# A change to a kernel

A Trainium2 kernel in raw Bass. Each change is traced through the code before it is run; then its result is given, and at the end why.

## The inputs

From the reference program:

~~~python
D_MODEL = 1024
BATCH = 1
SEQ = 256
DEPTH = 1
RET_HEADS = 4
RET_DK = 128
RET_DV = 256
RET_CHUNK = 128
ROPE_BASE = 10000.0
ATT_PATTERNS = ((128, 1), (512, 4), (2048, 16))
ATT_GROUPS = 3
ATT_HEADS_PER_GROUP = 4
ATT_HEADS = ATT_GROUPS * ATT_HEADS_PER_GROUP
ATT_DH = 128
ATT_QBLOCK = 128
REL_BUCKETS = 32
REL_MAX_EXACT = REL_BUCKETS // 2
REL_MAX_DIST = 2048
N_EXPERTS = 32
TOP_K = 4
D_EXPERT = D_MODEL
SWIGLU_LIMIT = 7.0
SWIGLU_ALPHA = 1.702
MOE_BLOCK = 128
EPS = 1e-6
GN_EPS = 1e-5
RET_QK_W = RET_HEADS * RET_DK
RET_V_W = RET_HEADS * RET_DV
ATT_W = ATT_HEADS * ATT_DH
ATT_OUT_W = ATT_HEADS_PER_GROUP * ATT_DH
IN_SPLITS = (RET_QK_W, RET_QK_W, RET_V_W, RET_V_W, ATT_W, ATT_W, ATT_W, D_MODEL, D_MODEL)
IN_W = 9728
DEPTH_2 = 2
N_MIXERS = 2
HEAD_DIM = 64
N_MIX_HEADS = 12
W_MIX = N_MIX_HEADS * HEAD_DIM
N_MEM_HEADS = 4
W_MEM = N_MEM_HEADS * HEAD_DIM
N_MEM = 256
GMLP_CHUNK = 128
MOBA_BLOCK = 256
MOBA_TOPK = 3
MOBA_Q_BLOCK = 64
LN_EPS = 1e-5
def setup_inputs(seed=0):
    out = dict(first_inputs(seed))
    for name, value in second_inputs(seed + 1).items():
        if name != "x":
            out[name + "_2"] = value
    return out
def setup_inputs(seed=0):
    import zlib
    import numpy as np
    out = dict(_drawn_inputs(seed))
    spreads = {}
    factors = {'g_mix': 4.208,
     'rel_bias': 5.609,
     'g_ffn': 3.565,
     'b_router': 5.51,
     'b_mlp1': 8.0,
     'b_mlp2': 45.157,
     'g_final': 2.715,
     'a_ln_v_g_2': 89.906,
     'a_ln_v_b_2': 91.574,
     'a_b_s_2': 8.948,
     'mem_2': 2.758,
     'w_mem_kv_2': 2.694}
    for name, (base, spread) in spreads.items():
        noise = np.random.default_rng([zlib.crc32(name.encode()), seed]).standard_normal(out[name].shape)
        drawn = base * np.exp(spread * noise) if base else spread * noise
        out[name] = __import__('jax').numpy.asarray(drawn.astype(out[name].dtype))
    for name, factor in factors.items():
        out[name] = (out[name] * factor).astype(out[name].dtype)
    return out
~~~

## The kernel

This version passes the check below. Parts that the changes do not touch are left out, as marked.

~~~python
import math
from contextlib import ExitStack
import numpy as np
import concourse.bass as bass
from concourse import mybir
FP32 = mybir.dt.float32
F32R = mybir.dt.float32r
I32 = mybir.dt.int32
ALU = mybir.AluOpType
ACT = mybir.ActivationFunctionType
AX = mybir.AxisListType
P = 128
S = 256
T = S // P
D = 1024
KC = D // P
N = 512
IN_W = 9728
RH, RDK, RDV = 4, 128, 256
PATTERNS = ((128, 1), (512, 4), (2048, 16))
AG, AH, ADH = 3, 4, 128
BUCKETS, MAX_EXACT, MAX_DIST = 32, 16, 2048
E = 32
CAP = 64
ROUNDS = S // CAP
LIMIT, SWISH = 7.0, 1.702
EPS, GN_EPS, LN_EPS = 1e-6, 1e-5, 1e-5
NEG = -1.0e30
HEADS, DH = 12, 64
W_MIX, W_MEM, M_HEADS, N_MEM = HEADS * DH, 256, 4, 256
# ... lines 31 to 33 left out
ALPHA = (2.0 * DEPTH_2) ** 0.25
SLOT = 2048
RING = 12
BANKS = 8
WIDE = 256
UNIT = SLOT // 2
BUFFERS = 4
TAB = 384
TABLES = {
# ... lines 43 to 46 left out
AT, TABLE_W = {}, {}
# ... lines 48 to 53 left out
def bucket_of(dist):
    ratio = np.log(np.maximum(dist, 1).astype(np.float32) / np.float32(MAX_EXACT)) / np.float32(math.log(MAX_DIST / MAX_EXACT))
    large = np.minimum(MAX_EXACT + (ratio * np.float32(BUCKETS - MAX_EXACT)).astype(np.int32), BUCKETS - 1)
    return np.where(dist < MAX_EXACT, dist, large)
def shape_constants():
    tables = {name: np.zeros((P, w), np.float32) for name, w in TABLE_W.items()}
    def put(name, value):
        table, a, w = AT[name]
        tables[table][:, a:a + w] = np.asarray(value, np.float32).reshape(P, w)
# ... lines 63 to 91 left out
    def __init__(self, name, by, slots, units):
        self.name, self.by, self.slots, self.units = name, by, slots, units
        self.index = self.bank = self.freed = self.before = self.hi = None
        self.apart = False
class Jobs:
    def __init__(self, banks):
        self.banks, self.turn = list(banks), 0
        self.list, self.by_name, self.counts, self.last_in = [], {}, {"act": 0, "dve": 0}, {}
        self.jobs = self.highs = self.parts = 0
        self.slots, self.units, self.released, self.raw_released = [], [], {}, {}
# ... lines 102 to 109 left out
        for part in range(parts):
# ... lines 111 to 114 left out
    def rows(self, w, col, n=N):
        per = SLOT // n
        total = w.shape[0] // P
        return [self._slot("rows", w[P * k:P * min(k + per, total), col:col + n].rearrange("(k p) n -> p k n", p=P)) for k in range(0, total, per)]
    def wide(self, w, col):
        return [self._slot("wide", w[:, col:col + WIDE].rearrange("(k p) n -> p k n", p=P))]
    def raw(self, src):
        return [self._slot("raw", src)]
    def add(self, name, by, slots=(), bank=None, high=False):
        job = Job(name, by, list(slots), [u for q in slots for u in self.slots[q][2]])
        job.index = self.jobs
# ... lines 126 to 129 left out
        job.bank, job.before = bank, self.last_in.get(bank)
# ... lines 131 to 139 left out
        return job
    def pair(self, name, by, slots, apart=False):
        for t in range(T):
            self.add(f"{name}t{t}", by, slots).apart = apart
    def piece(self, name, slots):
        job = Job(name, None, list(slots), [])
        self.list.append(job)
        self.parts += 1
        self.raw_released[slots[-1]] = ("part", self.parts)
# ... lines 149 to 162 left out
    def full(self, name):
        return self.by_name[name].index + 1
# ... lines 165 to 187 left out
class Stream:
    def __init__(self, nc, sem, jobs, ring, ring_slots, high, low):
        self.nc, self.jobs, self.ring, self.ring_slots, self.high, self.low = nc, jobs, ring, ring_slots, high, low
        self.full, self.part = sem("full"), sem("part_done")
        self.freed = {"act": sem("freed_by_act"), "dve": sem("freed_by_dve")}
        self.slot_here = [sem(f"slot_here{k}") for k in range(ring_slots)]
        self.hi_ready, self.lo_ready = sem("hi_ready"), sem("lo_ready")
    def wait_tensor(self, eng, release):
        which, n = release
        eng.wait_ge(self.full if which == "full" else self.part, n)
    def wait_freed(self, eng, name):
        job = self.jobs.by_name[name]
        eng.wait_ge(self.freed[job.by], job.freed)
    def wait_here(self, eng, q):
        eng.wait_ge(self.slot_here[q % self.ring_slots], 16 * (q // self.ring_slots + 1))
    def load(self, sp, q):
        kind, src, _ = self.jobs.slots[q]
        if q >= self.ring_slots:
            old = q - self.ring_slots
            if self.jobs.slots[old][0] == "raw":
                self.wait_tensor(sp, self.jobs.raw_released[old])
            else:
                sp.wait_ge(self.lo_ready, self.jobs.slots[old][2][-1] + 1)
        k, n = src.shape[1], src.shape[2]
        at = (q % self.ring_slots) * SLOT
        sp.dma_start(self.ring[:, at:at + k * n].rearrange("p (k n) -> p k n", n=n), src).then_inc(self.slot_here[q % self.ring_slots], 16)
    def views(self, u):
        q, part, chunks, n = self.jobs.units[u]
        at = (q % self.ring_slots) * SLOT
        if self.jobs.slots[q][0] == "wide":
            raw = self.ring[:, at:at + SLOT].rearrange("p (k n) -> p k n", k=KC)[:, :, P * part:P * part + P]
            return raw, *(b[:, u % BUFFERS, :].rearrange("p (k n) -> p k n", k=KC) for b in (self.high, self.low))
        raw = self.ring[:, at + UNIT * part:at + UNIT * part + chunks * n]
        return raw, self.high[:, u % BUFFERS, 0:chunks * n], self.low[:, u % BUFFERS, 0:chunks * n]
    def split_high(self, act, u):
        raw, hi, _ = self.views(u)
        self.wait_here(act, self.jobs.units[u][0])
        if u >= BUFFERS:
            self.wait_tensor(act, self.jobs.released[u - BUFFERS])
        self.nc.scalar.copy(hi, raw).then_inc(self.hi_ready, 1)
    def split_low(self, dve, u):
        raw, hi, lo = self.views(u)
        dve.wait_ge(self.hi_ready, u + 1)
        self.nc.vector.tensor_tensor(lo, raw, hi.bitcast(FP32), ALU.subtract).then_inc(self.lo_ready, 1)
    def start(self, pe, job):
        if job.before is not None:
            pe.wait_ge(self.freed[job.before.by], job.before.freed)
# ... lines 235 to 260 left out
    def transposed(self, pe, job, bank, xh, xl):
        for a, u in enumerate(job.units):
            pe.wait_ge(self.lo_ready, u + 1)
            for k in range(KC):
                out = bank[:, S * a:S * a + S]
                hi, lo = (b[:, u % BUFFERS, P * k:P * k + P] for b in (self.high, self.low))
                self.nc.tensor.matmul(out, hi, xh[:, k, :], start=k == 0, stop=False)
                self.nc.tensor.matmul(out, hi, xl[:, k, :], start=False, stop=False)
                last = self.nc.tensor.matmul(out, lo, xh[:, k, :], start=False, stop=k == KC - 1)
            last.then_inc(self.full if u == job.units[-1] else self.part, 1)
class Chain:
    def __init__(self, eng, sem):
        self.eng, self.sem, self.n = eng, sem, 0
    def __call__(self, ins):
        self.n += 1
        ins.then_inc(self.sem, 1)
        self.eng.wait_ge(self.sem, self.n)
    def mark(self, ins):
        self.n += 1
        ins.then_inc(self.sem, 1)
    def sync(self):
        self.eng.wait_ge(self.sem, self.n)
def free(tile, at, *shape):
    w = int(np.prod(shape))
    v = tile[:, at:at + w]
    if len(shape) == 1:
        return v
    names = "abcd"[:len(shape)]
    return v.rearrange("p (%s) -> p %s" % (" ".join(names), " ".join(names)), **{n: s for n, s in zip(names[1:], shape[1:])})
def const(M, name, *shape):
    table, a, w = AT[name]
    return free(M[table], a, *(shape or (w,)))
def mixer(nc, M, A, scratch):
    x_sb, bank, small = M["x"], M["bank"], M["small"]
    ctx = ExitStack()
    RING_MIX = 4
    base = M["base"]
    arena = ctx.enter_context(nc.sbuf_tensor("mixer_arena", [P, 18944], FP32))
    M = dict(M, mixer=ctx.enter_context(nc.sbuf_tensor("mixer_consts", [P, TABLE_W["mixer"]], FP32)))
    ring = ctx.enter_context(nc.sbuf_tensor("mixer_ring", [P, RING_MIX * SLOT], FP32))
    high = ctx.enter_context(nc.sbuf_tensor("mixer_w_hi", [P, BUFFERS, UNIT], F32R))
    low = ctx.enter_context(nc.sbuf_tensor("mixer_w_lo", [P, BUFFERS, UNIT], F32R))
    xh = ctx.enter_context(nc.sbuf_tensor("mixer_x_hi", [P, 2 * KC, S], F32R))
    xl = ctx.enter_context(nc.sbuf_tensor("mixer_x_lo", [P, 2 * KC, S], F32R))
# ... lines 305 to 332 left out
    ident = const(M, "ident")
    jobs = Jobs(range(BANKS - 1))
    w_in = A["w_in"][0]
    def ada_slot(g, k):
        return jobs.raw(A["w_ada"][0, k * P:(k + 1) * P, SLOT * g:SLOT * (g + 1)].rearrange("p (k n) -> p k n", k=4))
    ada_left = [(g, k) for g in (1, 2) for k in range(KC)]
    def some_ada():
        if ada_left:
            g, k = ada_left.pop(0)
            if k < KC - 1:
                jobs.piece(f"ada{g}.{k}", ada_slot(g, k))
            else:
                jobs.add(f"ada{g}", "dve", ada_slot(g, k), bank=BANKS - 1)
# ... lines 346 to 412 left out
    with ctx:
        def sem(name):
            return ctx.enter_context(nc.semaphore("mix_" + name))
# ... lines 416 to 427 left out
        def high_places(job, b, parts=None):
            parts = xh if parts is None else parts
            name = job.name
            if name.startswith("ao"):
                h, t = units[int(name[2:])]
                return parts[:, KC + h, P * t:P * t + P], b[:, 0:P]
            t, half = (int(name[4]) // 2, int(name[4]) % 2) if name.startswith("retT") else (int(name[2]), int(name[3]))
            at = 4 * half + (KC if name.startswith("retT") else 0)
            return parts[:, at:at + 4, P * t:P * t + P], b.rearrange("p (k s) -> p k s", k=4)
        @block.sync
        def _(sp):
            sp.dma_start(c8, A["c"][0].rearrange("(k p) -> k p", p=P)).then_inc(tiny_here, 16)
            sp.dma_start(M["b12"][:, :], A["b_ada"][0].rearrange("(k n) -> k n", n=N)).then_inc(tiny_here, 16)
            for table in ("common", "mixer"):
                sp.dma_start(M[table][:, :], A["table_" + table]).then_inc(const_here, 16)
            sp.dma_start(x_sb[:, :, :], A["x"][0].rearrange("(t p) d -> p t d", p=P)).then_inc(x_here, 16)
            sp.dma_start(g_row.unsqueeze(1), A["g_mix"][0:1, :].partition_broadcast(P)).then_inc(row_here, 16)
            for q in range(len(jobs.slots)):
                stream.load(sp, q)
# ... lines 447 to 461 left out
        def _(act):
            chain = Chain(act, act_step)
            def rms_roots(src):
                for t in range(T):
                    nc.scalar.activation(hnat[:, t, :], src[:, t, :], ACT.Square, accum_out=sumsq[:, t:t + 1]).then_inc(squares_ready, 1)
                act.wait_ge(mean_ready, 1)
                nc.scalar.activation(rstd, rstd, ACT.Sqrt).then_inc(root_ready, 1)
            for what, job in jobs.sequence():
# ... lines 470 to 476 left out
                if job.hi:
                    act.wait_ge(full, job.index + 1)
                    dst, src = high_places(job, b)
                    nc.scalar.copy(dst, src).then_inc(xh_ready, 1)
                    continue
                if job.by != "act":
# ... lines 483 to 542 left out
        def _(dve):
# ... lines 544 to 557 left out
            def divide(u):
                w = P * (units[u][1] + 1)
                wait_freed(dve, f"sb{u}")
                step(nc.vector.tensor_tensor(rsum[:, u % 2:u % 2 + 1], lsum[:, u % 2, 0:1], lsum[:, u % 2, 1:2], ALU.add))
                step(nc.vector.reciprocal(rsum[:, u % 2:u % 2 + 1], rsum[:, u % 2:u % 2 + 1]))
                pr = probs[:, u % 2, :, 0:w]
                nc.vector.tensor_scalar(pr, pr, rsum[:, u % 2:u % 2 + 1], None, ALU.mult).then_inc(probs_ready, 1)
            for what, job in jobs.sequence():
# ... lines 566 to 572 left out
                if job.hi:
                    dve.wait_ge(full, job.index + 1)
                    dve.wait_ge(xh_ready, job.hi)
                    dst, src = high_places(job, b, xl)
                    nc.vector.tensor_tensor(dst, src, high_places(job, b)[0].bitcast(FP32), ALU.subtract).then_inc(freed_by_dve, 1)
                    if name[:2] == "ao" and 1 < int(name[2:]) + 1 < len(units):
                        divide(int(name[2:]) + 1)
# ... lines 580 to 602 left out
                if name.startswith("mod"):
# ... lines 604 to 606 left out
                    if n < 4:
                        dve.wait_ge(row_here, 16)
                        dst, row = gs, g_row
                    else:
                        dve.wait_ge(ffn_row_here, 16)
                        dst, row = rows_mod[:, 2, :], g_ffn_row
                    nc.vector.scalar_tensor_tensor(dst[:, half:half + N], b, 1.0, row[:, half:half + N], ALU.add, ALU.mult).then_inc(freed_by_dve, 1)
                    if n == 3:
                        dve.wait_ge(freed_by_dve, job.freed)
# ... lines 616 to 686 left out
        def _(pe):
# ... lines 688 to 690 left out
            def ada_products(b, q, k):
                stream.wait_here(pe, q)
                at = (q % RING_MIX) * SLOT
                for j in range(4):
                    last = nc.tensor.matmul(b[32 * j:32 * j + 32, :], csb[:, k, :], ring[:, at + N * j:at + N * j + N], start=k == 0, stop=False)
                return last
            for job in jobs.list:
# ... lines 698 to 710 left out
                if name == "cT":
                    last = nc.tensor.transpose(b[:, 0:KC], c8[:, :], ident[0:KC, 0:KC])
                elif name.startswith("tab"):
                    g = int(name[3:])
# ... lines 715 to 718 left out
                elif name.startswith("ada"):
                    g = int(name[3:])
                    ada_products(b, job.slots[0], KC - 1)
                    for j in range(4):
                        pick = ident[0:12, 4 * g + j:4 * g + j + 1].to_broadcast([12, 32])
                        last = nc.tensor.matmul(b[32 * j:32 * j + 32, :], pick, b12[:, :], start=False, stop=True)
                elif name.startswith("mod"):
                    n = int(name[3:])
# ... lines 727 to 729 left out
                elif name.startswith("hT") or name.startswith("mT"):
# ... lines 731 to 736 left out
                    for k in range(4):
                        last = nc.tensor.transpose(b[:, P * k:P * k + P], src[:, t, N * half + P * k:N * half + P * k + P], ident)
                elif name.startswith("rT"):
                    i, t = int(name[2]), int(name[3])
                    pe.wait_ge(rot_ready, T * i + t + 1)
                    for h in range(RH):
                        last = nc.tensor.transpose(b[:, P * h:P * h + P], rot[:, t, i, h, :], ident)
                elif name.startswith("retT"):
                    n = int(name[4])
                    pe.wait_ge(ret_ready, n // 2 + 1)
                    for k in range(4):
                        at = N * (n % 2) + P * k
                        last = nc.tensor.transpose(b[:, P * k:P * k + P], rg[:, n // 2, at:at + P], ident)
                elif name.startswith("rs"):
                    h, t = units[int(name[2:])]
# ... lines 752 to 765 left out
                elif name[:2] in ("sa", "sb"):
# ... lines 767 to 772 left out
                    for g in ((0, 1) if name[1] == "a" else (2,)):
                        out = b[:, S * (g % 2):S * (g % 2) + w]
                        nc.tensor.matmul(out, aqT[:, AH * g + h, P * t:P * t + P], akT[:, AH * g + h, 0:w], start=True, stop=False)
                        last = nc.tensor.matmul(out, anti, hankel[:, g, h, S - w:S], start=False, stop=True)
                elif name.startswith("pT"):
                    u, n = int(name[2:-1]), int(name[-1])
                    pe.wait_ge(probs_ready, u + 1)
                    for g in range(AG):
                        last = nc.tensor.transpose(b[:, P * g:P * g + P], probs[:, u % 2, g, P * n:P * n + P], ident)
                elif name.startswith("ao"):
                    u = int(name[2:])
# ... lines 784 to 806 left out
def experts(nc, M, A):
    x_sb, psum, bank, small = M["x"], M["psum"], M["bank"], M["small"]
    ctx = ExitStack()
    ring = ctx.enter_context(nc.sbuf_tensor("expert_ring", [P, RING * SLOT], FP32))
    arena = ctx.enter_context(nc.sbuf_tensor("expert_arena", [P, 10752], FP32))
    actT = ctx.enter_context(nc.sbuf_tensor("expert_hT", [P, KC, S], FP32))
    bias = ctx.enter_context(nc.sbuf_tensor("expert_bias", [P, D + N], F32R))
    own = ctx.enter_context(nc.sbuf_tensor("expert_own", [P, 2, P], F32R))
    b1, b2 = bias[:, 0:D], bias[:, D:D + N]
    hn = free(arena, 0, T, D)
    bias_raw = free(arena, 2048, D + N)
    wr = free(arena, 3584, KC, E)
    br = free(arena, 3840, E)
    pick = free(arena, 3872, T, 2, CAP)
    gated = free(arena, 4128, T, P)
    xg = free(arena, 4384, KC, 2, CAP)
    glu, sig, lin, act_out = (free(arena, 5408 + N * i, N) for i in range(4))
    aT = free(arena, 7456, 4, P)
    gatedT = free(arena, 7968, 2, T, P)
    y_sb = free(arena, 8480, N)
    zeros = free(arena, 8992, N)
    logits = free(arena, 9504, T, E)
    hit = free(arena, 9568, T, 4, E)
    weighed = free(arena, 9824, T, 4, E)
    chosen = free(arena, 10080, T, E)
    gates = free(arena, 10144, T, E)
    place = free(arena, 10208, T, E)
    rows_mod = free(M["base"], 0, 4, D)
    sumsq, rstd = small[:, 0:2], small[:, 2:4]
    top, gate4, first = free(small, 8, T, 8), free(small, 24, T, 4), free(small, 32, T, 8)
    negtop, gsum, most = small[:, 48:50], small[:, 50:52], small[:, 52:53]
    warm = small[:, 54:56]
    index, flags = M["index"], M["flags"]
    ident, ones, before = const(M, "ident"), const(M, "ones"), const(M, "before")
    halves, rows32 = const(M, "halves"), const(M, "rows32")
    numbers = const(M, "slots", ROUNDS, P)
    U, BA, BT, BY, BG = psum[:, 4 * N:6 * N], 4, 5, 6, 7
    UP, DOWN = KC, 4
    PAIRS = E // 2
    jobs = Jobs(range(BANKS))
    for t in range(T):
        for half in range(2):
            jobs.add(f"hT{t}{half}", "act" if half else "dve")
    for t in range(T):
        jobs.add(f"lg{t}", "dve")
    for t in range(T):
        jobs.add(f"pl{t}", "dve")
    jobs.add("count", "dve")
    with ctx:
        def sem(name):
            return ctx.enter_context(nc.semaphore("moe_" + name))
        full, freed_by_act, freed_by_dve = sem("full"), sem("freed_by_act"), sem("freed_by_dve")
        freed = {"act": freed_by_act, "dve": freed_by_dve}
        up_here, down_here = [sem(f"up_here{k}") for k in range(UP)], [sem(f"down_here{k}") for k in range(DOWN)]
        up_used, down_used = sem("up_used"), sem("down_used")
        row_here, bias_here = sem("row_here"), sem("bias_here")
        high_ready, bias_ready = sem("high_ready"), sem("bias_ready")
        step_sem, zero_ready = sem("dve_step"), sem("zero_ready")
        squares_ready, mean_ready, root_ready, h_ready = sem("squares_ready"), sem("mean_ready"), sem("root_ready"), sem("h_ready")
        negtop_ready, exp_ready, chosen_ready, flags_ready = sem("negtop_ready"), sem("exp_ready"), sem("chosen_ready"), sem("flags_ready")
        own_ready, gated_ready, picked, gathered, xg_ready = sem("own_ready"), sem("gated_ready"), sem("picked"), sem("gathered"), sem("xg_ready")
        glu_ready, sig_ready, a_ready, aT_full, aT_ready = sem("glu_ready"), sem("sig_ready"), sem("a_ready"), sem("aT_full"), sem("aT_ready")
        lin_ready, prod_ready = sem("lin_ready"), sem("prod_ready")
        gatedT_full, gatedT_ready, y_ready, sums_done = sem("gatedT_full"), sem("gatedT_ready"), sem("y_ready"), sem("sums_done")
        block = ctx.enter_context(nc.Block())
        def wait_freed(eng, name):
            job = jobs.by_name[name]
            eng.wait_ge(freed[job.by], job.freed)
        def further_rounds(eng, one_round):
            eng.wait_ge(flags_ready, 1)
            with eng.Fori(1, ROUNDS) as r:
                flag = eng.value_load(flags[0:1, bass.ds(r, 1)], min_val=0, max_val=1)
                with eng.If(flag == 1):
                    one_round(r)
                eng.nop()
        @block.sync
        def _(sp):
            def up_load(i, e, k, free_first):
                if free_first:
                    sp.wait_ge(up_used, (i - 1) * UP + k + 1)
                src = A["w_mlp1"][0, bass.ds(e, 1), P * k:P * (k + 1), :].rearrange("o p n -> p (o n)")
                sp.dma_start(ring[:, SLOT * k:SLOT * (k + 1)], src).then_inc(up_here[k], 16)
            def down_load(i, e, k, free_first):
                if free_first:
                    sp.wait_ge(down_used, (i - 1) * DOWN + k + 1)
                dst = ring[:, SLOT * (UP + k):SLOT * (UP + k + 1)].rearrange("p (k n) -> p k n", k=2)
                src = A["w_mlp2"][0, bass.ds(e, 1), 2 * P * k:2 * P * (k + 1), :].rearrange("o (k p) n -> p (o k) n", p=P)
                sp.dma_start(dst, src).then_inc(down_here[k], 16)
            sp.dma_start(M["later"][:, :], A["table_later"]).then_inc(row_here, 16)
            sp.dma_start(wr, A["w_router"][0].rearrange("(k p) e -> p k e", p=P)).then_inc(row_here, 16)
            sp.dma_start(br.unsqueeze(1), A["b_router"][0:1, :].partition_broadcast(P)).then_inc(row_here, 16)
            for h in range(2):
                for part in range(2):
                    r = CAP * h + E * part
                    sp.dma_start(bias_raw[r:r + E, 0:D], A["b_mlp1"][0, :, D * h:D * h + D]).then_inc(bias_here, 16)
                    sp.dma_start(bias_raw[r:r + E, D:D + N], A["b_mlp2"][0, :, N * h:N * h + N]).then_inc(bias_here, 16)
            def one_round(r):
                later = not isinstance(r, int)
                for k in range(UP):
                    up_load(r * E, 0, k, later)
                for k in range(DOWN):
                    down_load(r * E, 0, k, later)
                for k in range(UP):
                    up_load(r * E + 1, 1, k, True)
                with sp.Fori(2, E) as e:
                    for k in range(UP):
                        up_load(r * E + e, e, k, True)
                    for k in range(DOWN):
                        down_load(r * E + e - 1, e - 1, k, True)
                for k in range(DOWN):
                    down_load(r * E + E - 1, E - 1, k, True)
            one_round(0)
            further_rounds(sp, one_round)
        @block.scalar
        def _(act):
            for t in range(T):
                nc.scalar.activation(hn[:, t, :], x_sb[:, t, :], ACT.Square, accum_out=sumsq[:, t:t + 1]).then_inc(squares_ready, 1)
            act.wait_ge(mean_ready, 1)
            nc.scalar.activation(rstd, rstd, ACT.Sqrt).then_inc(root_ready, 1)
# ... lines 926 to 933 left out
            def gather_out(pairs, part):
                act.wait_ge(gathered, pairs * 2 + part + 1)
                nc.scalar.copy(xg[:, 4 * part:4 * part + 4], bank[BG].rearrange("p (k j s) -> p k j s", k=4, j=2)).then_inc(xg_ready, 1)
            def sigmoid(i):
                act.wait_ge(glu_ready, i + 1)
                nc.scalar.activation(sig, glu, ACT.Sigmoid, scale=SWISH).then_inc(sig_ready, 1)
            def y_out(i):
                act.wait_ge(down_used, (i + 1) * DOWN)
                nc.scalar.copy(y_sb, bank[BY]).then_inc(y_ready, 1)
            def aT_out(i):
                act.wait_ge(aT_full, i + 1)
                nc.scalar.copy(aT, bank[BA].rearrange("p (k s) -> p k s", k=4)).then_inc(aT_ready, 1)
            def one_round(r):
                i0 = r * E
# ... lines 948 to 969 left out
        def _(dve):
# ... lines 971 to 976 left out
            for t in range(T):
                step(nc.vector.scalar_tensor_tensor(hn[:, t, :], x_sb[:, t, :], rstd[:, t:t + 1], rows_mod[:, 2, :], ALU.mult, ALU.mult))
                nc.vector.tensor_tensor(hn[:, t, :], hn[:, t, :], rows_mod[:, 1, :], ALU.add).then_inc(h_ready, 1)
            for t in range(T):
                dve.wait_ge(full, jobs.full(f"hT{t}0"))
# ... lines 982 to 1013 left out
            for h in range(2):
                r = slice(CAP * h + E, CAP * h + 2 * E)
                nc.vector.tensor_tensor(bias[r, :], bias_raw[r, :], bias[r, :].bitcast(FP32), ALU.subtract).then_inc(bias_ready, 1)
            def choose(r, p):
                nc.vector.tensor_tensor(pick, numbers[:, bass.ds(r, 1), 0:CAP].unsqueeze(1).to_broadcast([P, T, 2, CAP]),
                                        place[:, :, bass.ds(p * 2, 2)].unsqueeze(3).to_broadcast([P, T, 2, CAP]), ALU.is_equal).then_inc(picked, 1)
            def choose_own(e, par):
                nc.vector.tensor_scalar(own[:, par, :], halves, rows32[:, bass.ds(e, 1)], None, ALU.mult).then_inc(own_ready, 1)
            def gate(r, e):
                for t in range(T):
                    nc.vector.scalar_tensor_tensor(gated[:, t, :], numbers[:, bass.ds(r, 1), :].rearrange("p o s -> p (o s)"), place[:, t, bass.ds(e, 1)],
                                                   gates[:, t, bass.ds(e, 1)].to_broadcast([P, P]), ALU.is_equal, ALU.mult).then_inc(gated_ready, 1)
            def gatedT_out(i, par):
                dve.wait_ge(gatedT_full, i + 1)
                nc.vector.tensor_copy(gatedT[:, par], bank[BT][:, 0:T * P].rearrange("p (t s) -> p t s", t=T)).then_inc(gatedT_ready, 1)
            def activate(i):
                dve.wait_ge(up_used, (i + 1) * UP)
                both = U.rearrange("p (n two) -> p n two", two=2)
                nc.vector.tensor_scalar(glu, both[:, :, 0], LIMIT, None, ALU.min).then_inc(glu_ready, 1)
                nc.vector.tensor_scalar(lin, both[:, :, 1], LIMIT, -LIMIT, ALU.min, ALU.max).then_inc(lin_ready, 1)
                dve.wait_ge(lin_ready, i + 1)
                dve.wait_ge(glu_ready, i + 1)
                nc.vector.scalar_tensor_tensor(lin, lin, 1.0, glu, ALU.add, ALU.mult).then_inc(prod_ready, 1)
                dve.wait_ge(prod_ready, i + 1)
                dve.wait_ge(sig_ready, i + 1)
                nc.vector.tensor_tensor(act_out, lin, sig, ALU.mult).then_inc(a_ready, 1)
            def one_round(r):
                i0 = r * E
                if not isinstance(r, int):
                    dve.wait_ge(gathered, r * PAIRS * 2)
                    dve.wait_ge(gatedT_full, i0)
                    dve.wait_ge(down_used, i0 * DOWN)
                choose(r, 0)
                choose_own(0, 0)
# ... lines 1048 to 1050 left out
                with dve.Fori(0, PAIRS - 1) as p:
# ... lines 1052 to 1057 left out
                    activate(i)
                    dve.wait_ge(down_used, (i - 1) * DOWN + 1)
                    choose_own(e + 1, 0)
                    gatedT_out(i, 1)
                    gate(r, e + 1)
                    activate(i + 1)
                    dve.wait_ge(down_used, i * DOWN + 1)
                    choose_own(e + 2, 1)
                i = i0 + E - 1
# ... lines 1067 to 1073 left out
        def _(pe):
            def start(name):
                job = jobs.by_name[name]
                if job.before is not None:
                    pe.wait_ge(freed[job.before.by], job.before.freed)
                return bank[job.bank]
            for t in range(T):
                pe.wait_ge(h_ready, t + 1)
                for half in range(2):
                    b = start(f"hT{t}{half}")
                    for k in range(4):
                        at = N * half + P * k
                        last = nc.tensor.transpose(b[:, P * k:P * k + P], hn[:, t, at:at + P], ident)
                    last.then_inc(full, 1)
            pe.wait_ge(row_here, 48)
            for t in range(T):
                wait_freed(pe, f"hT{t}0")
                wait_freed(pe, f"hT{t}1")
                b = start(f"lg{t}")
                for k in range(KC):
                    last = nc.tensor.matmul(b[:, 0:E], actT[:, k, P * t:P * t + P], wr[:, k, :], start=k == 0, stop=k == KC - 1)
                last.then_inc(full, 1)
            for t in range(T):
                pe.wait_ge(chosen_ready, t + 1)
                b = start(f"pl{t}")
                for j in range(t + 1):
                    last = nc.tensor.matmul(b[:, 0:E], before if j == t else ones, chosen[:, j, :], start=j == 0, stop=j == t)
                last.then_inc(full, 1)
            b = start("count")
            for j in range(T):
                last = nc.tensor.matmul(b[:, 0:E], ones, chosen[:, j, :], start=j == 0, stop=j == T - 1)
            last.then_inc(full, 1)
            wait_freed(pe, "count")
            pe.wait_ge(zero_ready, 1)
            for n in range(4):
                nc.tensor.matmul(bank[n], zeros[:, 0:P], zeros, start=True, stop=False)
            def gather(pairs, part, first_of_all=False):
                pe.wait_ge(picked, pairs + 1)
                if not first_of_all:
                    pe.wait_ge(xg_ready, pairs * 2 + part)
                for k in range(4):
                    for t in range(T):
                        at = P * (4 * part + k)
                        last = nc.tensor.matmul(bank[BG][:, P * k:P * k + P], hn[:, t, at:at + P], pick[:, t].rearrange("p j s -> p (j s)"), start=t == 0, stop=t == T - 1)
                last.then_inc(gathered, 1)
            def up(i, pairs, j):
                pe.wait_ge(own_ready, i + 1)
                for n in range(2):
                    nc.tensor.matmul(U[:, N * n:N * n + N], own[:, j, :], b1[:, N * n:N * n + N], start=True, stop=False)
                for k in range(UP):
                    if j == 0 and k % 4 == 0:
                        pe.wait_ge(xg_ready, pairs * 2 + k // 4 + 1)
                    pe.wait_ge(up_here[k], (i + 1) * 16)
                    for n in range(2):
                        for h in range(2):
                            at = SLOT * k + 2 * N * h + N * n
                            last = nc.tensor.matmul(U[CAP * h:CAP * h + CAP, N * n:N * n + N], xg[:, k, j, :], ring[:, at:at + N], start=False, stop=k == UP - 1)
                    last.then_inc(up_used, 1)
            def emptied(i):
                pe.wait_ge(aT_ready, i + 1)
                pe.wait_ge(gatedT_ready, i + 1)
            def down(i, j):
                nc.tensor.matmul(bank[BY], own[:, j, :], b2, start=True, stop=False)
                for k in range(KC):
                    if k % 2 == 0:
                        pe.wait_ge(down_here[k // 2], (i + 1) * 16)
                    for h in range(2):
                        at = SLOT * UP + D * k + N * h
                        last = nc.tensor.matmul(bank[BY][CAP * h:CAP * h + CAP, :], aT[:, k % 4, CAP * (k // 4):CAP * (k // 4) + CAP], ring[:, at:at + N], start=False, stop=k == KC - 1)
                    if k % 2:
                        last.then_inc(down_used, 1)
            def transposes(i):
                pe.wait_ge(a_ready, i + 1)
                for k in range(4):
                    last = nc.tensor.transpose(bank[BA][:, P * k:P * k + P], act_out[:, P * k:P * k + P], ident)
                last.then_inc(aT_full, 1)
                pe.wait_ge(gated_ready, (i + 1) * T)
                for t in range(T):
                    last = nc.tensor.transpose(bank[BT][:, P * t:P * t + P], gated[:, t, :], ident)
                last.then_inc(gatedT_full, 1)
            def scatter(i, j):
                pe.wait_ge(y_ready, i + 1)
                for t in range(T):
                    for h in range(2):
                        nc.tensor.matmul(bank[2 * t + h], gatedT[CAP * h:CAP * h + CAP, j, t, :], y_sb[CAP * h:CAP * h + CAP, :], start=False, stop=False)
            def one_round(r):
                later = not isinstance(r, int)
                i0, p0 = r * E, r * PAIRS
                gather(p0, 0, not later)
                gather(p0, 1)
                if later:
                    emptied(i0 - 1)
                up(i0, p0, 0)
                transposes(i0)
                with pe.Fori(0, PAIRS - 1) as p:
                    i = i0 + p * 2 + 1
                    emptied(i - 1)
                    up(i, p0 + p, 1)
                    down(i - 1, 0)
                    gather(p0 + p + 1, 0)
                    transposes(i)
                    gather(p0 + p + 1, 1)
# ... lines 1176 to 1193 left out
            for n in range(4):
                last = nc.tensor.matmul(bank[n], zeros[:, 0:P], zeros, start=False, stop=True)
            last.then_inc(sums_done, 1)
            pe.wait_ge(sums_done, 1)
def layer(nc, M, A, i, out=None):
    x_sb, bank, small = M["x"], M["bank"], M["small"]
    ctx = ExitStack()
    RING_LAYER = 4
    QK = W_MIX // P
    CAT, HID, MEM = KC, KC, 2 * KC
    arena = ctx.enter_context(nc.sbuf_tensor(f"layer{i}_arena", [P, 9728], FP32))
    ring = ctx.enter_context(nc.sbuf_tensor(f"layer{i}_ring", [P, RING_LAYER * SLOT], FP32))
    high = ctx.enter_context(nc.sbuf_tensor(f"layer{i}_w_hi", [P, BUFFERS, UNIT], F32R))
    low = ctx.enter_context(nc.sbuf_tensor(f"layer{i}_w_lo", [P, BUFFERS, UNIT], F32R))
    xh = ctx.enter_context(nc.sbuf_tensor(f"layer{i}_x_hi", [P, HID + FC2, S], F32R))
    xl = ctx.enter_context(nc.sbuf_tensor(f"layer{i}_x_lo", [P, HID + FC2, S], F32R))
# ... lines 1210 to 1223 left out
    bs = M["b12"][:, 0:P]
    ident, upto, causal = const(M, "ident"), const(M, "upto"), const(M, "causal")
    jobs = Jobs(range(BANKS))
    w_kv, w_in = A["w_mem_kv_2"], A["b_w_in_2" if i else "a_w_in_2"][0]
# ... lines 1228 to 1230 left out
    def scores(u):
        by = "act" if units[u][0] == "mem" else "dve"
        jobs.add(f"sa{u}", by)
        jobs.add(f"sb{u}", by)
    def weights_over(u):
        kind, c, t = units[u]
        for n in range(2 if kind == "mem" else t + 1):
            jobs.add(f"pT{u}:{n}", "act")
    def transposes(name):
        for t in range(T):
            for half in range(2):
                jobs.add(f"{name}{t}{half}", "dve", high=True)
# ... lines 1243 to 1273 left out
        def some():
            if fill:
                name, col = fill.pop(0)
                if name[0] == "v":
                    jobs.pair(name, "act", jobs.rows(w_in, col, WIDE))
                else:
                    jobs.add(name, "act", jobs.wide(w_in, col))
# ... lines 1281 to 1301 left out
    with ctx:
        def sem(name):
            return ctx.enter_context(nc.semaphore(f"layer{i}_{name}"))
        stream = Stream(nc, sem, jobs, ring, RING_LAYER, high, low)
        full, freed_by_act, freed_by_dve, wait_freed = stream.full, stream.freed["act"], stream.freed["dve"], stream.wait_freed
        xh_ready, hid_high, hid_low = sem("xh_ready"), sem("hid_high"), sem("hid_low")
# ... lines 1308 to 1314 left out
        def two_parts(job, b, parts):
            name = job.name
            if name.startswith("ao"):
                kind, c, t = units[int(name[2:])]
                at = CAT + (QK if kind == "mem" else 2 * c)
                return parts[:, at:at + 2, P * t:P * t + P], b[:, 0:2 * P].rearrange("p (a s) -> p a s", a=2)
            if name.startswith("mixT"):
                at = CAT + 2 * int(name[4])
                return parts[:, at:at + 2, :], b.rearrange("p (a s) -> p a s", a=2)
            t, half = int(name[-2]), int(name[-1])
            at = 4 * half + (MEM if name[0] == "m" else 0)
            return parts[:, at:at + 4, P * t:P * t + P], b.rearrange("p (k s) -> p k s", k=4)
# ... lines 1327 to 1341 left out
        def _(pool):
            if i == 0:
                for n, name in enumerate(("a_ln_v_g_2", "a_ln_v_b_2")):
                    pool.dma_start(v_rows[:, n, :].unsqueeze(1), A[name][0:1, :].partition_broadcast(P)).then_inc(v_rows_here, 16)
                pool.wait_ge(sums_taken, 2 * T)
                pool.wait_ge(squares_ready, T)
                pool.dma_start(ws, A["a_w_s_2"][0].rearrange("g t s -> t g s")).then_inc(ws_here, 16)
            for n, name in enumerate(("ln_mix_g_2", "ln_mix_b_2", "ln_ffn_g_2", "ln_ffn_b_2")):
                pool.dma_start(rows[:, n, :].unsqueeze(1), A[name][i:i + 1, :].partition_broadcast(P)).then_inc(rows_here, 16)
            pool.wait_ge(rows_here, 64)
        @block.scalar
        def _(act):
            roots = [0]
            def take_root(t):
                roots[0] += 1
                act.wait_ge(var_ready, roots[0])
                nc.scalar.activation(root[:, t:t + 1], mv[:, t, 1:2], ACT.Sqrt).then_inc(root_ready, 1)
            def final_roots():
                for t in range(T):
                    act.wait_ge(x_sums_ready, 2 * (t + 1))
                    nc.scalar.activation(squares[:, t, :], x_sb[:, t, :], ACT.Square, accum_out=sumsq[:, t:t + 1]).then_inc(squares_ready, 1)
                act.wait_ge(mean_ready, 1)
                nc.scalar.activation(rstd, rstd, ACT.Sqrt).then_inc(fin_root_ready, 1)
            for what, job in jobs.sequence():
# ... lines 1366 to 1372 left out
                if job.hi:
                    act.wait_ge(full, job.index + 1)
                    dst, src = two_parts(job, b, xh)
                    nc.scalar.copy(dst, src).then_inc(xh_ready, 1)
                    continue
                if name.startswith("fu"):
# ... lines 1379 to 1382 left out
                if name[:2] in ("sa", "sb"):
# ... lines 1384 to 1387 left out
                    for n in range(2):
                        at = 2 * part + n
                        dst = probs[:, u % 2, at, 0:w]
                        last = nc.scalar.activation(dst, pair[:, n, :] if kind == "mem" else dst, ACT.Exp, bias=negmax[:, u % 2, at:at + 1], accum_out=lsum[:, u % 2, at:at + 1])
                        if n == 1 and kind == "mem":
                            last.then_inc(freed_by_act, 1)
# ... lines 1394 to 1404 left out
                if name[:2] in ("vn", "un"):
                    n, t = int(name[2]), int(name[4])
                    w = W_MIX - N if n else N
                    dst = v_nat if name[0] == "v" else u_nat
                    last = nc.scalar.activation(dst[:, t, N * n:N * n + w], b[:, 0:w], ACT.Gelu_apprx_tanh)
                elif name == "qm":
# ... lines 1411 to 1434 left out
        def _(dve):
            step = Chain(dve, step_sem)
            roots = [0]
            def take_sums():
                for t in range(T):
                    for half in range(2):
                        cols = slice(N * half, N * half + N)
                        nc.vector.tensor_tensor(squares[:, t, cols], bank[2 * t + half], rows[:, 3, cols], ALU.mult).then_inc(sums_taken, 1)
                        dve.wait_ge(sums_taken, 2 * t + half + 1)
                        nc.vector.tensor_tensor(x_sb[:, t, cols], x_sb[:, t, cols], squares[:, t, cols], ALU.add).then_inc(x_sums_ready, 1)
            def final_norm():
                dve.wait_ge(squares_ready, T)
                nc.vector.tensor_scalar(rstd, sumsq, 1.0 / D, EPS, ALU.mult, ALU.add).then_inc(mean_ready, 1)
                dve.wait_ge(fin_root_ready, 1)
                step(nc.vector.reciprocal(rstd, rstd))
                dve.wait_ge(fin_here, 16)
                for t in range(T):
                    nc.vector.scalar_tensor_tensor(x_sb[:, t, :], x_sb[:, t, :], rstd[:, t:t + 1], g_fin, ALU.mult, ALU.mult).then_inc(fin_ready, 1)
            def norm(t, pieces, v, g, b, ready):
                step(nc.vector.bn_aggr(mv[:, t, :], stats[:, t, 0:pieces, :]))
                nc.vector.tensor_scalar(mv[:, t, 1:2], mv[:, t, 1:2], LN_EPS, None, ALU.add).then_inc(var_ready, 1)
                step.mark(nc.vector.scalar_tensor_tensor(v, v, mv[:, t, 0:1], g, ALU.subtract, ALU.mult))
                roots[0] += 1
                dve.wait_ge(root_ready, roots[0])
                step(nc.vector.reciprocal(root[:, t:t + 1], root[:, t:t + 1]))
                nc.vector.scalar_tensor_tensor(v, v, root[:, t:t + 1], b, ALU.mult, ALU.add).then_inc(ready, 1)
            def divide(u):
                kind, c, t = units[u]
                w = S if kind == "mem" else P * (t + 1)
                if kind == "mem":
                    wait_freed(dve, f"sb{u}")
                else:
                    dve.wait_ge(exp_ready, 2 * (u - T) + 2)
                step(nc.vector.reciprocal(lsum[:, u % 2, :], lsum[:, u % 2, :]))
                pr = probs[:, u % 2, :, 0:w]
                nc.vector.tensor_tensor(pr, pr, lsum[:, u % 2, :].unsqueeze(2).to_broadcast([P, 4, w]), ALU.mult).then_inc(probs_ready, 1)
            def hidden_low(n):
                wait_freed(dve, f"fu{n}")
                dve.wait_ge(hid_high, n + 1)
                places = (slice(None), slice(HID + 2 * n, HID + 2 * n + 2), slice(None))
                nc.vector.tensor_tensor(xl[places], hid[:, n % 2, :].rearrange("p (a s) -> p a s", a=2), xh[places].bitcast(FP32), ALU.subtract).then_inc(hid_low, 1)
            for what, job in jobs.sequence():
# ... lines 1477 to 1487 left out
                if job.hi:
                    dve.wait_ge(full, job.index + 1)
                    dve.wait_ge(xh_ready, job.hi)
                    dst, src = two_parts(job, b, xl)
                    nc.vector.tensor_tensor(dst, src, two_parts(job, b, xh)[0].bitcast(FP32), ALU.subtract).then_inc(freed_by_dve, 1)
                    if name[:2] == "ao" and int(name[2:]) + 1 < len(units):
                        divide(int(name[2:]) + 1)
# ... lines 1495 to 1559 left out
            def pair_of(job, at, ready=None):
                other = jobs.by_name[job.name[:-1] + "1"]
                stream.start(pe, other)
                stream.natural(pe, (job, other), [bank[j.bank][:, 0:jobs.slots[j.slots[0]][1].shape[2]] for j in (job, other)], xh[:, at:, :], xl[:, at:, :], ready)
# ... lines 1564 to 1662 left out
def layers(nc, M, A, out):
    layer(nc, M, A, 0)
    layer(nc, M, A, 1, out)
def program(nc, A, out):
    scratch = nc.dram_tensor("bias_by_distance", (AG * AH, TAB), FP32, kind="Internal").ap()
    with ExitStack() as ctx:
        def sb(name, shape, dt=FP32):
            return ctx.enter_context(nc.sbuf_tensor(name, shape, dt))
        psum = ctx.enter_context(nc.psum_tensor("psum", [P, BANKS * N], FP32))
        M = {
# ... lines 1673 to 1689 left out
def kernel(**inputs):
# ... lines 1691 to 1695 left out
    arrays, A = {}, {}
    tables, onehot = shape_constants()
    for name, a in [*inputs.items(), *(("table_" + n, a) for n, a in tables.items()), ("onehot", onehot)]:
        a = _np.ascontiguousarray(a)
        arrays[f"in_{name}_dram"] = a
        A[name] = nc.dram_tensor(f"in_{name}_dram", a.shape, _mybir.dt.from_np(a.dtype), kind="ExternalInput").ap()
    out = nc.dram_tensor("out_dram", (1, S, D), FP32, kind="ExternalOutput").ap()
# ... lines 1703 to 1706 left out
~~~

## The check

Each version is built for the chip and then run in the instruction-level simulator with its race detector on. The run must end, and the outputs must be finite and agree with the reference within bounds. A version can fail by a data race, a semaphore race, a deadlock, NaN or inf, wrong values, a read of memory that it has not written, or a refusal by the build. The simulator fills memory that was never written with NaN and refuses most reads of bytes that still belong to an earlier tile.

## Change 1, to the kernel above

~~~diff
--- before.py
+++ after.py
@@ -841,7 +841,8 @@
     halves, rows32 = const(M, "halves"), const(M, "rows32")
     numbers = const(M, "slots", ROUNDS, P)
     U, BA, BT, BY, BG = psum[:, 4 * N:6 * N], 4, 5, 6, 7
-    UP, DOWN = KC, 4
+    UP, DOWN = 4, 2
+    WIDE_SLOT = 2 * SLOT
     PAIRS = E // 2
     jobs = Jobs(range(BANKS))
     for t in range(T):
@@ -884,14 +885,13 @@
             def up_load(i, e, k, free_first):
                 if free_first:
                     sp.wait_ge(up_used, (i - 1) * UP + k + 1)
-                src = A["w_mlp1"][0, bass.ds(e, 1), P * k:P * (k + 1), :].rearrange("o p n -> p (o n)")
-                sp.dma_start(ring[:, SLOT * k:SLOT * (k + 1)], src).then_inc(up_here[k], 16)
+                src = A["w_mlp1"][0, bass.ds(e, 1), 2 * P * k:2 * P * (k + 1), :].rearrange("o (p k) n -> p (o k n)", k=2)
+                sp.dma_start(ring[:, WIDE_SLOT * k:WIDE_SLOT * (k + 1)], src).then_inc(up_here[k], 16)
             def down_load(i, e, k, free_first):
                 if free_first:
                     sp.wait_ge(down_used, (i - 1) * DOWN + k + 1)
-                dst = ring[:, SLOT * (UP + k):SLOT * (UP + k + 1)].rearrange("p (k n) -> p k n", k=2)
-                src = A["w_mlp2"][0, bass.ds(e, 1), 2 * P * k:2 * P * (k + 1), :].rearrange("o (k p) n -> p (o k) n", p=P)
-                sp.dma_start(dst, src).then_inc(down_here[k], 16)
+                src = A["w_mlp2"][0, bass.ds(e, 1), 4 * P * k:4 * P * (k + 1), :].rearrange("o (p k) n -> p (o k n)", k=4)
+                sp.dma_start(ring[:, WIDE_SLOT * (UP + k):WIDE_SLOT * (UP + k + 1)], src).then_inc(down_here[k], 16)
             sp.dma_start(M["later"][:, :], A["table_later"]).then_inc(row_here, 16)
             sp.dma_start(wr, A["w_router"][0].rearrange("(k p) e -> p k e", p=P)).then_inc(row_here, 16)
             sp.dma_start(br.unsqueeze(1), A["b_router"][0:1, :].partition_broadcast(P)).then_inc(row_here, 16)
@@ -1113,39 +1113,42 @@
                     pe.wait_ge(xg_ready, pairs * 2 + part)
                 for k in range(4):
                     for t in range(T):
-                        at = P * (4 * part + k)
-                        last = nc.tensor.matmul(bank[BG][:, P * k:P * k + P], hn[:, t, at:at + P], pick[:, t].rearrange("p j s -> p (j s)"), start=t == 0, stop=t == T - 1)
+                        at = 2 * P * (2 * part + k // 2) + k % 2
+                        last = nc.tensor.matmul(bank[BG][:, P * k:P * k + P], hn[:, t, at:at + 2 * P - 1:2], pick[:, t].rearrange("p j s -> p (j s)"), start=t == 0, stop=t == T - 1)
                 last.then_inc(gathered, 1)
             def up(i, pairs, j):
                 pe.wait_ge(own_ready, i + 1)
                 for n in range(2):
                     nc.tensor.matmul(U[:, N * n:N * n + N], own[:, j, :], b1[:, N * n:N * n + N], start=True, stop=False)
-                for k in range(UP):
+                for k in range(KC):
                     if j == 0 and k % 4 == 0:
                         pe.wait_ge(xg_ready, pairs * 2 + k // 4 + 1)
-                    pe.wait_ge(up_here[k], (i + 1) * 16)
+                    if k % 2 == 0:
+                        pe.wait_ge(up_here[k // 2], (i + 1) * 16)
                     for n in range(2):
                         for h in range(2):
                             at = SLOT * k + 2 * N * h + N * n
-                            last = nc.tensor.matmul(U[CAP * h:CAP * h + CAP, N * n:N * n + N], xg[:, k, j, :], ring[:, at:at + N], start=False, stop=k == UP - 1)
-                    last.then_inc(up_used, 1)
+                            last = nc.tensor.matmul(U[CAP * h:CAP * h + CAP, N * n:N * n + N], xg[:, k, j, :], ring[:, at:at + N], start=False, stop=k == KC - 1)
+                    if k % 2:
+                        last.then_inc(up_used, 1)
             def emptied(i):
                 pe.wait_ge(aT_ready, i + 1)
                 pe.wait_ge(gatedT_ready, i + 1)
             def down(i, j):
                 nc.tensor.matmul(bank[BY], own[:, j, :], b2, start=True, stop=False)
                 for k in range(KC):
-                    if k % 2 == 0:
-                        pe.wait_ge(down_here[k // 2], (i + 1) * 16)
+                    if k % 4 == 0:
+                        pe.wait_ge(down_here[k // 4], (i + 1) * 16)
                     for h in range(2):
                         at = SLOT * UP + D * k + N * h
                         last = nc.tensor.matmul(bank[BY][CAP * h:CAP * h + CAP, :], aT[:, k % 4, CAP * (k // 4):CAP * (k // 4) + CAP], ring[:, at:at + N], start=False, stop=k == KC - 1)
-                    if k % 2:
+                    if k % 4 == 3:
                         last.then_inc(down_used, 1)
             def transposes(i):
                 pe.wait_ge(a_ready, i + 1)
+                rows_of = act_out.rearrange("p (s k) -> p k s", k=4)
                 for k in range(4):
-                    last = nc.tensor.transpose(bank[BA][:, P * k:P * k + P], act_out[:, P * k:P * k + P], ident)
+                    last = nc.tensor.transpose(bank[BA][:, P * k:P * k + P], rows_of[:, k, :], ident)
                 last.then_inc(aT_full, 1)
                 pe.wait_ge(gated_ready, (i + 1) * T)
                 for t in range(T):
~~~

### Trace

1. The diff, hunk by hunk.
 - Constants: `UP` goes from 8 to 4, `DOWN` from 4 to 2, and `WIDE_SLOT = 4096` is new. These size the semaphore lists `up_here` and `down_here` and enter every count that names them.
 - `up_load` and `down_load`: wider DMAs from `w_mlp1` and `w_mlp2`, with rows grouped as `(p k)`, into `ring` at multiples of `WIDE_SLOT`.
 - `gather`: the `hn` operand is taken with step 2, into bank 7.
 - `up`: the loop runs over `KC`, with a wait and an increment every second chunk; it reads `ring` and writes `U` (banks 4 and 5).
 - `down`: a wait and an increment every fourth chunk; it reads `ring` and writes `bank[BY]` (bank 6).
 - `transposes`: `act_out` is taken with step 4, into bank 4.

2. Loads. The ring has 12 * 2048 = 24576 words per partition. Up slots lie at 4096*k for k = 0..3, covering 0..16384. Down slots lie at 4096*(4+k) for k = 0, 1, covering 16384..24576. The total fits exactly. For up, source rows 256k..256k+255 become partition p with rows 256k+2p and 256k+2p+1, 2 * 2048 = 4096 words. For down, rows 512k+4p+c for c = 0..3 give 4 * 1024 = 4096 words. In both, `o` has size 1 and `k n` is contiguous in DRAM, so the grouping `(o k n)` is one run. Shapes agree on both sides.

3. Gather. Does the stepped `hn` match the new row order? For part 1, k = 3, `at` = 256*(2+1) + 1 = 769 and the slice is 769:1024:2, which is 128 columns with the last at 1023. So chunk 7 holds rows 768+2p+1. The up slot 3 holds, in its second half, exactly rows 768+2p+1. Part 0, k = 0 gives columns 0, 2, .., 254, matching the first half of slot 0. The step runs along the free dimension, and partitions still come from dim 0. This place is consistent.

4. Up. Chunk k is read at `SLOT * k + 2 * N * h + N * n`. For k = 5 that starts at 10240 = 4096*2 + 2048, the second half of slot 2, as loaded. The wait `up_here[k // 2]` at even k covers both halves. `up_used` rises at k = 1, 3, 5, 7, four per expert, so `up_load` for slot k waits for `(i - 1) * 4 + k + 1`, which is the increment after that slot's second half. `activate` waits for `(i + 1) * UP` = 4 per expert. These counts agree.

5. Transposes. `rows_of[:, k, :]` picks columns 4s+k. The act_out partition half h holds hidden units 512h + column, so `aT` partition s, chunk k, half h holds unit 512h+4s+k. Down chunk k contracts against half k//4 and c = k%4, and the DMA put row 512*(k//4)+4p+k%4 there. The layouts agree, if the ring address in `down` is the loaded one.

6. Down counts. The waits on `down_here[k // 4]` come at k = 0 and 4. `down_used` rises at k = 3 and 7, two per expert, matching `y_out` with `(i + 1) * DOWN`. The `choose_own` wait `(i - 1) * DOWN + 1` is met after chunk 3 of `down(i - 1)`, after the bias matmul that reads `own` (matmuls complete in program order, as the Trainium skill's TensorE page states). So `own` is still guarded.

7. Down address. Where does `down` read? The line is kept: `at = SLOT * UP + D * k + N * h`. With the old `UP` = 8 it began at 2048*8 = 16384. With `UP` = 4 it begins at 8192. For k = 0..7 and h = 0, 1 it reads 8192..16384. The down DMAs write `WIDE_SLOT * (UP + k)`, 16384..24576. Those two ranges do not meet. The bytes that are read are up slots 2 and 3. `SLOT * UP` was not widened along with the load side.

8. Is the misplaced read at least ordered against the writers of those bytes? First pass of the PE loop, p = 0, i = 1: `up(1, p0, 1)`, then `down(0, 0)`. On the sync queue, round 0 issues up loads 0, down loads 0 and up loads 1 (each after `up_used` of expert 0). Then in `sp.Fori(2, E)` with e = 2 it reaches `up_load(2, 2, 2, True)`, which waits for `up_used >= (2 - 1) * 4 + 3` = 7. That value is reached by chunk 5 of `up(1)`, before `down(0)` is issued on the PE queue. The DMA then writes ring 8192..12288, and the k = 3 load, released at 8 by the last chunk of `up(1)`, writes 12288..16384.

9. Does any other wait hold those DMAs until `down(0)` has read? The sync queue's `down_used` waits stand in `down_load(i, ...)`, for `(i - 1) * DOWN + k + 1`. The first is for `down_load(1)`, which comes after all four `up_load(2)` in the loop body. So nothing before `up_load(2)` k = 2 or 3 waits on `down_used`. In a middle trip, e = 10: before `up_load(10)`, the previous trip's `down_load(8)` waited for `down(7)`. `down(8)` follows `up(9)` on PE and reads slots 2 and 3 while `up_load(10)`, released by `up(9)`, may write them. The same gap stands for each e from 2 to 31. The last pair is similar only in lines partly left out (`one_round`); the finding does not need them.

10. Could the read be harmless in value? The contents at `down(0)` would be `w_mlp1` rows of expert 1, or of expert 2 where the DMA lands early, in place of `w_mlp2` of expert 0. The bytes are written and finite, so neither NaN nor an unwritten read arises here; the result would be wrong for every expert even without the race. The weights are loaded once and the waits still count up, so no hang follows.

11. Operand legality. The stepped `hn` and `act_out` slices are fp32 SBUF operands of matmul and transpose, with step 2 and 4 elements along the partition. Nothing in the printed code or the Trainium skill refuses a step in the free dimension, so the build has no evident objection.

12. Weighing. Every other hunk holds together: the row orders of `gather` and `transposes` match the loads, and the counts match. The one kept line `at = SLOT * UP + D * k + N * h` now addresses up slots 2 and 3. The earliest consequence is at expert 0: `down(0)` on PE and the sync DMAs of `up_load(2)` touch ring 8192..16384 with no wait between them, and this ordering gap is present on every schedule. Wrong values also follow, but only at the comparison after the run. The forecast is a data race reported by the detector, ahead of wrong values.

Verdict before the run: it fails with a data race (chance of passing: 2 in 100).

### Result

The version failed with a data race.

~~~text
RaceCondition: Single-core race (core 0)
WRITE(expert_ring) without proper synchronization with prior op READ(expert_ring) which is PE instruction #1905, but this WRITE is only synchronized with PE instructions through #1895. The current op is SDMA packets on HWDGE queue of SP (qSPDynamicHW) engines 0,1,2,3,4,5,6,7,8,9,10,11,12,13,14,15 (#101 on engine 0).
Prior Instruction I-4519 :  PE Matmult wait:S[moe_down_here0]>=R[PE_tmp_4516] out=[dt.float32@psum_set+3072:[[4096, 64], [1, 512]]] in=[dt.float32@expert_ring_set+8192:[[24576, 128], [1, 512]], dt.float32@expert_arena_set+7456:[[10752, 128], [1, 64]]] start_tensor_calc=False stop_tensor_calc=False tile_size=(128, 64) tile_position=(0, 0) 
Current Instruction I-3492 :  SP DMACopy out=[dt.float32@expert_ring_set+8192:[[24576, 128], [1, 4096]], R64[SP_bcreg0_lo:SP_bcreg0_hi]] in=[dt.float32@in_w_mlp1_dram_set:R[SP_tmp_3490][[4096, 128], [1, 4096]], R64[SP_bcreg0_lo:SP_bcreg0_hi]] queue=qSPDynamicHW mode=Copy oob_is_err=True cce_op=AluOpType.bypass single_packet=False ant_dge_precooked=True  update:S[moe_up_here2]+=16
~~~

## Trying a fix

Step 7 found this, with the order in steps 8 and 9: the prior Matmult's `expert_ring_set+8192` is `SLOT * UP` with `UP` = 4, and the current DMACopy to the same offset, updating `moe_up_here2`, is up slot 2. `down` must start at 16384.

~~~diff
--- before.py
+++ after.py
@@ -1141,5 +1141,5 @@
                         pe.wait_ge(down_here[k // 4], (i + 1) * 16)
                     for h in range(2):
-                        at = SLOT * UP + D * k + N * h
+                        at = WIDE_SLOT * UP + D * k + N * h
                         last = nc.tensor.matmul(bank[BY][CAP * h:CAP * h + CAP, :], aT[:, k % 4, CAP * (k // 4):CAP * (k // 4) + CAP], ring[:, at:at + N], start=False, stop=k == KC - 1)
                     if k % 4 == 3:
~~~

With `WIDE_SLOT * UP`, `down` reads 16384..24576, the bytes that `down_load` writes. `down_here[k // 4]` covers each read, and `down_used` after chunks 3 and 7 releases slots 0 and 1 for reloading. The ring still ends at 24576, and no count changes. The remaining risk is a value error that the race hid, or a left-out line holding an old literal count; the row orders recounted from the code agree, so a pass is likely. Chance of passing: 92 in 100.

The patched version passed the check.

The pass confirms the cause: with its base at 16384 `down` reads the bytes that `down_load` writes. The pass is a result of the simulator; no run on a chip is shown. The patch cures the fault, adds no wait and gives up no part of the change. The pass covers all hunks together and proves none alone. No other printed ring address needs mending.

## Why change 1 failed

The rule comes from the code and the message: an overwrite must be ordered after the last read of those bytes, and a wait gives that order only if the count it waits for is reached after that read. Before the change the loads and `down` shared the base `SLOT * UP`, and `down_used` guarded that read. A chip would be harmed: the code multiplies by `w_mlp1` values whatever the timing.

The trace in hindsight. The forecast was right. Steps 7 and 8 decided it, by the base 8192 and by the release at `up_used` 7 during `up(1)`.

Step 10 says "The weights are loaded once". `further_rounds(sp, one_round)` loads them again in each later round whose flag is 1.

Step 9 says the gap stands "for each e from 2 to 31". The printed loop calls `down(i - 1, 0)` with `i` odd, so it shows the gap for even `e`; the odd ones rested on left-out lines.

Step 10's second fault, wrong products, never reached its comparison in the failing run. The patched version removes it with the same line.

To carry over. When a change alters a slot count or slot width, recompute every offset built from those names, on the reading side as well as the loading side. Then check that the count which releases each slot is reached only after the reads that actually fall in it.
